# A change to a kernel

A Trainium2 kernel in Tile. Each change is traced through the code before it is run; then its result is given, and at the end why.

## The inputs

From the reference program:

~~~python
D_MODEL = 1024
BATCH = 1
SEQ = 512
DEPTH = 2
D_MIX = D_MODEL
W_GROUP = D_MIX // 4
HEAD_DIM = 64
ROT_DIM = HEAD_DIM // 4
ROPE_THETA = 500000.0
Q_BLOCK = 128
EPS = 1e-6
DSA_HEADS = W_GROUP // HEAD_DIM
IDX_HEADS = 8
IDX_DIM = 32
IDX_ROT = IDX_DIM // 4
DSA_TOPK = 256
NSA_HEADS = W_GROUP // HEAD_DIM
CMP_LEN = 32
CMP_STRIDE = 16
SLC_BLOCK = 64
SLC_TOPN = 16
WINDOW = 512
CONV_WIDTH = 3
POOL_GROUPS = 4
POOL_WINDOWS = (2, 4, 8, 16)
POOL_CH = W_GROUP // POOL_GROUPS
D_IN = sum(w for _, w in IN_SPLITS)
kernel_name = "hybrid_parallel_dsa_nsa_conv_pool"
take_rows = jax.vmap(lambda a, i: a[i])
_drawn_inputs = setup_inputs
def setup_inputs(seed: int = 0) -> dict:
    key = jax.random.key(seed)
    ks = jax.random.split(key, 11)
    f32 = jnp.float32
    x = jax.random.normal(ks[0], (BATCH, SEQ, D_MODEL), f32)
    norm_w = 1.0 + 0.1 * jax.random.normal(ks[1], (DEPTH, D_MODEL), f32)
    w_in = jax.random.normal(ks[2], (DEPTH, D_MODEL, D_IN), f32) * D_MODEL ** -0.5
    w_out = jax.random.normal(ks[3], (DEPTH, D_MIX, D_MODEL), f32) * D_MIX ** -0.5
    conv_w = jax.random.normal(ks[4], (DEPTH, CONV_WIDTH, W_GROUP), f32) * CONV_WIDTH ** -0.5
    pe_cmp = 0.02 * jax.random.normal(ks[5], (DEPTH, CMP_LEN, HEAD_DIM), f32)
    w_cmp_k = jax.random.normal(ks[6], (DEPTH, CMP_LEN * HEAD_DIM, HEAD_DIM), f32) * (CMP_LEN * HEAD_DIM) ** -0.5
    w_cmp_v = jax.random.normal(ks[7], (DEPTH, CMP_LEN * HEAD_DIM, HEAD_DIM), f32) * (CMP_LEN * HEAD_DIM) ** -0.5
    pool_w = jax.random.normal(ks[8], (DEPTH, POOL_GROUPS, POOL_CH, POOL_CH), f32) * POOL_CH ** -0.5
    pool_scale = 1.0 + 0.1 * jax.random.normal(ks[9], (DEPTH, W_GROUP), f32)
    final_norm_w = 1.0 + 0.1 * jax.random.normal(ks[10], (D_MODEL,), f32)
    return {"x": x, "norm_w": norm_w, "w_in": w_in, "w_out": w_out, "conv_w": conv_w,
            "pe_cmp": pe_cmp, "w_cmp_k": w_cmp_k, "w_cmp_v": w_cmp_v, "pool_w": pool_w,
            "pool_scale": pool_scale, "final_norm_w": final_norm_w}
def setup_inputs(seed=0):
    import zlib
    import numpy as np
    out = dict(_drawn_inputs(seed))
    spreads = {}
    factors = {'pe_cmp': 8.0}
    for name, (base, spread) in spreads.items():
        noise = np.random.default_rng([zlib.crc32(name.encode()), seed]).standard_normal(out[name].shape)
        drawn = base * np.exp(spread * noise) if base else spread * noise
        out[name] = __import__('jax').numpy.asarray(drawn.astype(out[name].dtype))
    for name, factor in factors.items():
        out[name] = (out[name] * factor).astype(out[name].dtype)
    return out
~~~

## The kernel

This version passes the check below. Parts that the changes do not touch are left out, as marked.

~~~python
import inspect
import re
from contextlib import ExitStack
import numpy as np
import concourse.bass as bass
import concourse.tile as tile
from concourse import mybir
from concourse._compat import with_exitstack
F32 = mybir.dt.float32
F32R = mybir.dt.float32r
BF16 = mybir.dt.bfloat16
AF = mybir.ActivationFunctionType
OP = mybir.AluOpType
AX = mybir.AxisListType
PSUM = bass.MemoryType.PSUM
P = 128
T = 512
NT = T // P
DM = 1024
KC = DM // P
DEPTH = 2
HD = 64
NH = 4
IH = 8
ID = 32
TOPK = 128
BIG = 10
# ... lines 28 to 35 stand in the diff
    def cs(pos, half):
        inv = (500000.0 ** (-np.arange(half) / half)).astype(np.float32)
        ang = (pos.astype(np.float32)[:, None] * inv[None, :]).astype(np.float64)
        c, s = np.cos(ang).astype(np.float32), np.sin(ang).astype(np.float32)
        return np.concatenate([c, c, -s, s], axis=1)
    for i in range(NT):
        pos = i * P + np.arange(P)
        tb[:, TB64 + 32 * i : TB64 + 32 * i + 32] = cs(pos, 8)
        tb[:, TB32 + 16 * i : TB32 + 16 * i + 16] = cs(pos, 4)
    tb[:32, TBC : TBC + 32] = cs(16 * np.arange(32) + 31, 8)
    for j in range(2):
        for h in range(2):
            w = (2, 4, 8, 16)[2 * j + h]
            rows = slice(64 * h, 64 * h + 64)
            tb[rows, TBN + 16 * j : TBN + 16 * j + 16] = 1.0 / np.minimum(np.arange(16) + 1, w)
            tb[rows, TBW + j] = 1.0 / w
    return tb
class View:
# ... lines 54 to 62 left out
    def bitcast(self, dt):
        return self._then(self.idx, "bitcast", (dt,), {})
    def to_broadcast(self, shape):
        return self._then(np.broadcast_to(self.idx, shape), "to_broadcast", (shape,), {})
    def rearrange(self, pattern, **sizes):
        def sides(s):
            return [t.strip("()").split() for t in re.findall(r"\([^)]*\)|\S+", s)]
        left, right = (sides(s) for s in pattern.split("->"))
        dims = {}
        for names, size in zip(left, self.shape):
            known = [sizes.get(n) for n in names]
            rest = size // int(np.prod([k for k in known if k]))
            dims.update((n, k if k else rest if len(names) > 1 else size) for n, k in zip(names, known))
        flat = [n for names in left for n in names]
        a = self.idx.reshape([dims[n] for n in flat])
        a = a.transpose([flat.index(n) for names in right for n in names])
        a = a.reshape([int(np.prod([dims[n] for n in names])) for names in right])
        return self._then(a, "rearrange", (pattern,), sizes)
    def region(self):
        n = self.tile.n
        rows = self.idx.reshape(self.idx.shape[0], -1)
        hit = np.zeros(n, bool)
        hit[rows[0] % n] = True
        return int(rows[0, 0]) // n, int(rows[-1, 0]) // n + 1, int.from_bytes(np.packbits(hit).tobytes(), "big")
# ... lines 87 to 93 left out
class Tile:
# ... lines 95 to 104 left out
    def real(self):
        if self.made is None:
# ... lines 107 to 109 left out
class Place:
    def __init__(self, pool, tag, bufs):
        self.pool, self.tag, self.bufs = pool, tag, bufs
# ... lines 113 to 115 left out
    def safe(self, t):
        for k, y in enumerate(self.waiting):
            if y is t:
                return True
            live = sum(1 for h in self.holds if h is not None and h.last >= y.first)
# ... lines 121 to 123 left out
    def tile(self, shape, dtype, name):
        t = Tile(self, shape, dtype, name)
        return t.view
# ... lines 127 to 139 left out
        self.tape, self.eng, self.real = tape, eng, real
# ... lines 141 to 144 left out
START = {"PE": 0, "DVE": 0, "ACT": 800, "POOL": 750, "SP": 800}
# ... lines 146 to 175 left out
class Tape:
# ... lines 177 to 183 left out
                        (("PE", nc.tensor), ("DVE", nc.vector), ("ACT", nc.scalar), ("POOL", nc.gpsimd),
                         ("SP", nc.sync))}
    def tile(self, pool, shape, dtype, name, tag, bufs=1):
        if tag not in self.places:
            self.places[tag] = Place(pool, tag, bufs)
        return self.places[tag].tile(shape, dtype, name)
    def staged(self, fn):
# ... lines 191 to 206 left out
    def record(self, eng, name, args, kw):
# ... lines 208 to 217 left out
        op.before = {}
# ... lines 219 to 228 left out
        for views, writes in ((op.ins, False), (op.outs, True)):
            for v in views:
                r0, r1, bits = v.region()
# ... lines 232 to 261 left out
    def cost(self, op):
# ... lines 263 to 269 left out
        if op.name == "dma_start":
            run = 4 * int(out.shape[-1] if out is not None else n)
            rows = n * (out.shape[0] if out is not None else P) * 4 // run
# ... lines 273 to 336 left out
    def schedule(self):
# ... lines 338 to 342 left out
        order = []
# ... lines 344 to 379 left out
        while len(order) < len(ops):
# ... lines 381 to 408 left out
            order.append(op)
            stale.add(e)
            for t in op.tiles:
                pl = t.place
                if t.slot is None:
# ... lines 414 to 425 left out
            for o in op.behind:
                o.left -= 1
                o.ready = max(o.ready, s + (occ if e == "PE" else op.dur + OWN[e]) if o.eng == e else s + op.seen + o.late)
# ... lines 429 to 432 left out
        return order
# ... lines 434 to 440 left out
    def play(self):
        order = self.schedule()
        for op in order:
            if op.group:
                op.kw["start"] = op.kw["stop"] = False
        for run, flag in ((order, "start"), (order[::-1], "stop")):
# ... lines 447 to 451 left out
        for op in order:
# ... lines 453 to 457 left out
def trunk(ctx: ExitStack, tc: tile.TileContext, x, norm_w, w_in, w_out, conv_w, pe_cmp, w_cmp_k, w_cmp_v,
          pool_w, pool_scale, final_norm_w, table, out):
    tape = Tape(tc.nc)
    x = x[0]
    out = out[0]
    V, S, G, PE, SP = (tape.engines[e] for e in ("DVE", "ACT", "POOL", "PE", "SP"))
    class Pool:
        def __init__(self, name, bufs, space=bass.MemoryType.SB):
            self.name, self.bufs = name, bufs
            self.real = ctx.enter_context(tc.tile_pool(name=name, bufs=1, space=space))
        def tile(self, shape, dtype, name, tag=None, bufs=None):
            return tape.tile(self, shape, dtype, name, tag or name, bufs or self.bufs)
# ... lines 470 to 472 left out
    wk = Pool("wk", 2)
    sm = Pool("sm", 4)
# ... lines 475 to 477 left out
    def nm(s):
        uid[0] += 1
        return f"{s}_{uid[0]}"
    def bank(tag, bufs):
        return pp.tile([P, 512], F32, name=nm(tag), tag=tag, bufs=bufs)
    def f(ap):
        return ap.bitcast(F32)
    def lo(eng, dst, src, hi):
        eng.tensor_sub(dst, src, f(hi))
    def load_w(src, segs, early=None, start=False):
        n = sum(c for _, c in segs)
        stage = res.tile([P, KC, 384], F32, name=nm("ws"), tag=early) if early else None
        @tape.staged
        def part(h):
            if early:
                st = stage[:, 2 * h : 2 * h + 2, :]
            else:
                st = wp.tile([P, 2, 384], F32, name=nm("st"), tag="st", bufs=4)
            o = 0
            for c0, c in segs:
                SP.dma_start(
                    st[:, :, o : o + c],
                    src[h * 256 : (h + 1) * 256, c0 : c0 + c].rearrange("(k p) c -> p k c", p=P))
                o += c
            if start:
                first_loads(h)
            wh = wp.tile([P, 2, 384], F32R, name=nm("wh"), tag="wh", bufs=6)
            wl = wp.tile([P, 2, 384], F32R, name=nm("wl"), tag="wl", bufs=6)
            S.activation(wh[:, :, :n], st[:, :, :n], AF.Copy)
            for k in range(2):
                lo(V if start and k else G, wl[:, k, :n], st[:, k, :n], wh[:, k, :n])
            return [(wh[:, k, :], wl[:, k, :]) for k in range(2)]
        return Weights(part, 2)
    def load_half(src, b, homes):
        @tape.staged
        def part(k):
            st = wp.tile([P, T], F32, name=nm("st"), tag="st", bufs=4)
            SP.dma_start(st, src[k * P : (k + 1) * P, half(b)])
            hi, lw = homes(k)
            S.activation(hi, st, AF.Copy)
            lo(G, lw, st, hi)
            return [(hi, lw)]
# ... lines 520 to 526 stand in the diff
            rh, rl = (v[:, c0 : c0 + n] for v in w[k])
            st, sp = k == order[0], k == order[-1]
# ... lines 529 to 534 stand in the diff
        for k in range(KC):
            lh, ll = (v[:, c0 : c0 + P] for v in w[k])
            PE.matmul(ps, lh, act[0][:, k, :], start=k == 0, stop=False)
            PE.matmul(ps, lh, act[1][:, k, :], start=False, stop=False)
            PE.matmul(ps, ll, act[0][:, k, :], start=False, stop=k == KC - 1)
        return ps
    def half(b):
        return slice(b * T, (b + 1) * T)
    def x_tile():
        return [wk.tile([P, T], F32, name=nm("x"), tag="big", bufs=BIG) for _ in range(2)]
    @tape.staged
    def load_x(xt, src, i):
        for b in range(2):
            SP.dma_start(xt[b], src[i * P : (i + 1) * P, half(b)])
    @tape.staged
    def load_g(eng, row):
        g = [wk.tile([P, T], F32, name=nm("g"), tag="rl", bufs=2) for _ in range(2)]
        for b in range(2):
# ... lines 553 to 559 stand in the diff
    V.memset(ident, 0.0)
    G.affine_select(ident, ident, pattern=[[-1, P]], compare_op=OP.not_equal, fill=1.0, base=0, channel_multiplier=1)
    @tape.staged
    def warm():
        idle = bank("tr", 3)
        for _ in range(WARM):
            PE.transpose(idle[:, :P], ident, ident)
    warm()
    @tape.staged
    def spread():
        pg = bank("tr", 3)
        PE.transpose(pg[:, 0:KC], g_row, ident[0:KC, 0:KC])
        g_col = res.tile([P, KC], F32, name="g_col", tag="sgb")
        V.tensor_copy(g_col, pg[:, 0:KC])
        g = [bank("s", 2) for _ in range(2)]
        for k in range(KC):
            PE.transpose(g[k // 4][:, k % 4 * P : (k % 4 + 1) * P], g_col[:, k : k + 1].to_broadcast([P, P]), ident)
        return g
    g_first = spread()
    tab = const.tile([P, TBL], F32, name="tab")
    mask = const.tile([P, T], F32, name="mask")
    hide = const.tile([P, P], F32, name="hide")
    cbias = const.tile([P, NT, 32], F32, name="cbias")
# ... lines 583 to 588 left out
        return t[:, :, 0], t
    mhalf = const.tile([P, 1], F32, name="mhalf")
    G.memset(mhalf, -0.5)
    far = const.tile([P, 1], F32, name="far")
    G.memset(far, -NEG)
    cw = const.tile([P, DEPTH, 3, 2], F32, name="cw")
    psc = const.tile([P, DEPTH, 2], F32, name="psc")
    gcol = const.tile([P, DEPTH - 1, KC], F32, name="gcol")
    pw = [const.tile([P, DEPTH, 2, P], F32R, name=f"pw{s}") for s in range(2)]
    e_spread = [const.tile([P, NH, P], F32R, name=f"es{s}") for s in range(2)]
# ... lines 599 to 605 stand in the diff
            G.memset(mask, 0.0)
            G.affine_select(mask[:, 384:], mask[:, 384:], pattern=[[-1, P]], compare_op=OP.is_ge, fill=NEG, base=0,
                            channel_multiplier=1)
    @tape.staged
    def late_constants():
        G.memset(cbias, 0.0)
        G.memset(cval, 1.0)
        G.memset(hide, 0.0)
        G.affine_select(hide, hide, pattern=[[-1, P]], compare_op=OP.is_ge, fill=-NEG, base=0, channel_multiplier=1)
        G.affine_select(cbias, cbias, pattern=[[P, NT], [-16, 32]], compare_op=OP.is_ge, fill=NEG, base=-31,
                        channel_multiplier=1)
        G.affine_select(cval, cval, pattern=[[-16, 32]], compare_op=OP.is_ge, fill=0.0, base=-31, channel_multiplier=1)
        for t_ in guarded:
            G.memset(t_[:, :, 1:2], 1.0e-30)
        for t_ in e_spread:
            for o_ in range(2):
                G.memset(f(t_)[HD * o_ : HD * o_ + HD, 1 - o_ :: 2, :], 0.0)
    @tape.staged
    def channel_constants():
        st = wp.tile([P, DEPTH, 2, P], F32, name=nm("st"), tag="st", bufs=4)
        G.memset(st, 0.0)
        for l in range(DEPTH):
            for j in range(2):
                SP.dma_start(cw[:, l, :, j], conv_w[l, :, j * P : (j + 1) * P].rearrange("t p -> p t"))
                for h in range(2):
                    SP.dma_start(st[64 * h : 64 * h + 64, l, j, 64 * h : 64 * h + 64], pool_w[l, 2 * j + h])
# ... lines 632 to 634 left out
        S.activation(pw[0], st, AF.Copy)
        lo(G, pw[1], st, pw[0])
    def mean_sq(xp, acc, last=True):
        junk = wk.tile([P, T], BF16, name=nm("junk"), tag="acc", bufs=3)
        ss = sm.tile([P, 1], F32, name=nm("ss"), tag="ss", bufs=10)
        if last and acc is not None:
            V.tensor_tensor_reduce(out=junk[:, : xp.shape[-1]], in0=xp, in1=xp, scale=1.0 / DM, scalar=acc, op0=OP.mult,
                                   op1=OP.add, accum_out=ss)
            return ss
        S.activation(junk[:, : xp.shape[-1]], xp, AF.Square, scale=DM**-0.5, accum_out=ss)
# ... lines 645 to 651 stand in the diff
            V.tensor_tensor_reduce(out=junk[b], in0=xt[b], in1=xt[b], scale=1.0 / DM, scalar=part[0] if b else EPS,
                                   op0=OP.mult, op1=OP.add, accum_out=part[b])
        ms = part[1]
        G.tensor_tensor(ms, ms, mhalf, OP.pow)
        y = norm_out()
        @tape.staged
        def quarter(q):
            b, c = q // 2, slice(q % 2 * 256, q % 2 * 256 + 256)
            V.scalar_tensor_tensor(y[b][:, c], xt[b][:, c], ms, g[b][:, c], op0=OP.mult, op1=OP.mult)
            ps = bank("tr", 3)
            for j in range(2):
# ... lines 663 to 669 stand in the diff
            quarter(q)
    def norm_out():
        return [wk.tile([P, T], F32, name=nm("xn"), tag=t, bufs=NT) for t in ("qa", "qb")]
    def rms(xt, g, ms=None):
        if ms is None:
            for b in range(2):
                ms = mean_sq(xt[b], ms, False)
        G.tensor_tensor(ms, ms, mhalf, OP.pow)
        y = norm_out()
        for b in range(2):
            if g is None:
                S.activation(y[b], xt[b], AF.Copy, scale=ms)
            else:
                V.scalar_tensor_tensor(y[b], xt[b], ms, g[b], op0=OP.mult, op1=OP.mult)
        return y
    @tape.staged
    def norm_tile(i, xt, g, hT, ms=None, col=None):
        xn = rms(xt, g, ms)
        ts = slice(i * P, (i + 1) * P)
        for b in range(2):
            ps = bank("tr", 3)
            for c in range(4):
                PE.transpose(ps[:, c * P : (c + 1) * P], xn[b][:, c * P : (c + 1) * P], ident)
            p3 = ps.rearrange("p (c t) -> p c t", c=4)
            if col is not None:
                V.tensor_mul(p3, p3, col[:, 4 * b : 4 * b + 4, None].to_broadcast([P, 4, P]))
            S.activation(hT[0][:, 4 * b : 4 * b + 4, ts], p3, AF.Copy)
# ... lines 697 to 703 stand in the diff
        eng.tensor_mul(t1, z[:, :, 0:r], bc(0, r))
        eng.tensor_mul(t2[:, :, 0:half], z[:, :, half:r], bc(r, half))
        eng.tensor_mul(t2[:, :, half:r], z[:, :, 0:half], bc(r + half, half))
        eng.tensor_add(z[:, :, 0:r], t1, t2)
    def pipeline(tasks, depth=4):
        active = []
        more = True
        while more or active:
            if more and len(active) < depth:
                t = next(tasks, None)
                if t is None:
                    more = False
                else:
                    active.append(t)
            active = [t for t in active if next(t, t) is not t]
# ... lines 719 to 725 stand in the diff
        win = w_in[l]
        def tk(i):
# ... lines 728 to 746 stand in the diff
                q = qiT[j // 2][:, j % 2, :, :]
                r = slice(ID * j, ID * j + ID)
# ... lines 749 to 755 stand in the diff
            for h in range(IH):
                ps = bank("s", 2)
                PE.matmul(ps[:, :n], qiT[h % 4 // 2][0:96, h % 2, h // 4, :], kiT[:, :n], start=True, stop=True)
                S.activation(ps[:, :n], ps[:, :n], AF.Relu)
                V.scalar_tensor_tensor(a[:, :n], ps[:, :n], wi[i][:, h : h + 1],
                                       a[:, :n] if h else mask[:, T - n :], op0=OP.mult, op1=OP.add)
                if h == 3:
                    yield
        @tape.staged
        def topk(i):
            n = P * (i + 1)
            a = acc[i][:, :n]
            m8 = sm.tile([P, 8], F32, name=nm("m8"), tag="m8", bufs=2)
# ... lines 769 to 771 left out
            S.activation(a, a, AF.Relu, scale=1.0e-8, bias=far)
        qT = {}
        kTA = [res.tile([P, T], F32R, name=nm("kTA"), tag=f"kTA{s}") for s in range(2)]
        vA = res.tile([P, NT, P], F32R, name=nm("vA"), tag="vA")
        kTB = [res.tile([P, 2, 32 + T], F32R, name=nm("kTB"), tag=f"kTB{s}") for s in range(2)]
        vB = res.tile([P, NT, 2, P], F32R, name=nm("vB"), tag="vB")
        gate = {}
        def stack_q(m, i, pq):
            q = wk.tile([P, NH, P], F32R, name=nm("q" + m), tag="q" + m, bufs=NT)
            p3 = pq[:, 0 : 2 * P].rearrange("p (a t) -> p a t", a=2)
            for e in range(2):
                r, o = slice(HD * e, HD * e + HD), slice(HD - HD * e, P - HD * e)
                S.activation(q[r, e::2, :], p3[r], AF.Copy)
# ... lines 785 to 817 stand in the diff
            ps = bank("mm", 2)
            lin_tok(ps, hT, i, w, 0, 268)
            yield
            kv = ps[:, 0:256].rearrange("p (b s d) -> p b s d", b=2, s=2)
            z = wk.tile([P, P], F32, name=nm("z"), tag="ph", bufs=3)
            S.activation(z.rearrange("p (b d) -> p b d", b=2), kv[:, :, 0, :], AF.Copy)
            S.activation(vB[:, i, :, 0:HD], kv[:, :, 1, :], AF.Copy)
            lo(V, vB[:, i, :, HD:P], kv[:, :, 1, :], vB[:, i, :, 0:HD])
            gt = sm.tile([P, NH, 3], F32, name=nm("gt"), tag="gt", bufs=NT)
            S.activation(gt.rearrange("p h b -> p (h b)"), ps[:, 256:268], AF.Tanh, scale=0.5)
            G.tensor_scalar(gt, gt, 1.0, 0.5, op0=OP.add, op1=OP.mult)
            gate[i] = gt
            rope(G, z.rearrange("p (h d) -> p h d", d=HD), 2, 8, tab[:, TB64 + 32 * i : TB64 + 32 * i + 32])
            yield
            pk = bank("tr", 3)
            PE.transpose(pk[:, 0:P], z, ident)
            kh, kl = (kTB[s][:, :, 32 + i * P : 32 + (i + 1) * P] for s in range(2))
            for b in range(2):
                r, o = slice(HD * b, HD * b + HD), slice(HD - HD * b, P - HD * b)
                for rows in (r, o):
                    S.activation(kh[rows, b, :], pk[r, 0:P], AF.Copy)
                for rows in (r, o):
                    lo(V, kl[rows, b, :], pk[r, 0:P], kh[r, b, :])
# ... lines 841 to 853 stand in the diff
            for a in range(2):
                PE.transpose(pq[:, a * P : (a + 1) * P], z[:, a * P : (a + 1) * P], ident)
            stack_q("b", i, pq)
        kcT = [kTB[s][:, 1, 0:32] for s in range(2)]
        for s in range(2):
            G.memset(f(kTB[s][:, 0, 0:32]), 0.0)
        vc = res.tile([P, P], F32R, name=nm("vc"), tag="vc")
        @tape.staged
        def compress(w):
            ps = lin_ch(hT, w, 0)
            pe = sm.tile([P, 16], F32, name=nm("pe"), tag="pe", bufs=1)
            for s in range(2):
                SP.dma_start(pe[HD * s : HD * s + HD], pe_cmp[l, 16 * s : 16 * s + 16, :].rearrange("t d -> d t"))
            us = []
            for s in range(2):
                u = wk.tile([P, T], F32, name=nm("u"), tag="cd", bufs=4)
                r = ps[HD * s : HD * s + HD, :]
                S.activation(u[0:HD, :], r, AF.Copy)
                S.activation(u[HD:P, 0:496], r[:, 16:512], AF.Copy)
                G.memset(u[HD:P, 496:512], 0.0)
                u3 = u.rearrange("p (n t) -> p n t", t=16)
                G.tensor_add(u3, u3, pe[:, None, :].to_broadcast([P, 32, 16]))
                us.append(u)
            return us
        @tape.staged
        def compressed(us):
            wts = []
            for q in range(2):
                for wsrc in (w_cmp_k, w_cmp_v):
                    wt = wp.tile([P, 8, HD], F32, name=nm("st"), tag="st", bufs=4)
                    for b in range(2):
                        r0 = b * 1024 + q * 512
                        SP.dma_start(wt[HD * b : HD * b + HD],
                                     wsrc[l, r0 : r0 + 512, :].rearrange("(t d) e -> d t e", d=HD))
                    wts.append(wt)
            pc = bank("tr", 3)
            before = None
            for t in range(16):
                for s in range(2):
                    op = PE.matmul(pc[32 * s : 32 * s + 32, 0:HD], us[s][:, t::16], wts[2 * (t // 8) + s][:, t % 8, :],
# ... lines 894 to 897 left out
            z = wk.tile([32, 2, HD], F32, name=nm("zc"), tag="om", bufs=1)
            S.activation(z, pc[0:32, None, 0:HD].to_broadcast([32, 2, HD]), AF.Copy)
            S.activation(vc[32:HD, 0:HD], pc[32:HD, 0:HD], AF.Copy)
            lo(V, vc[32:HD, HD:P], pc[32:HD, 0:HD], vc[32:HD, 0:HD])
            S.activation(vc[0:32], f(vc[32:HD]), AF.Copy)
            S.activation(vc[HD:P], f(vc[0:HD]), AF.Copy)
            rope(G, z, 2, 8, tab[0:32, TBC : TBC + 32], rows=32)
            pk = bank("tr", 3)
            PE.transpose(pk[:, 0:32], z.rearrange("p a d -> p (a d)"), ident[0:32, 0:32])
            S.activation(kcT[0], pk[:, 0:32], AF.Copy)
            lo(V, kcT[1], pk[:, 0:32], kcT[0])
        sg = {}
        @tape.staged
        def gates(m, j, w, c0):
            ps = lin_ch(hT, w, c0)
            if j == 0:
                sg[m] = res.tile([P, 2, T], F32, name=nm("sg"), tag="sg" + m)
            S.activation(sg[m][:, j, :], ps, AF.Tanh, scale=0.5)
            V.scalar_tensor_tensor(sg[m][:, j, :], sg[m][:, j, :], 1.0, ps, op0=OP.add, op1=OP.mult)
        @tape.staged
        def probs(m, i, kT, bias, gcol, cmp=None, sc=None):
# ... lines 919 to 922 left out
            big = [wk.tile([P, per, T // per], F32, name=nm("pb"), tag="big", bufs=BIG) for _ in range(NH // per)]
            pb = [big[h // per][:, h % per, :n] for h in range(NH)]
            mn = sm.tile([P, NH], F32, name=nm("mn"), tag="mn")
            rs, rg = sums()
            @tape.staged
            def head(h):
                p = pb[h]
                ps = bank("s", 2)
                PE.matmul(ps[:, : c + n], qT[m, i][:, h, :], kT[0][:, : c + n], start=True, stop=False)
                PE.matmul(ps[:, : c + n], qT[m, i][:, h, :], kT[1][:, : c + n], start=False, stop=True)
                if sc is not None:
                    o = sc[:, 32 * h : 32 * h + 32]
                    PE.matmul(o, qT[m, i][:, h, :], kcT[0], start=True, stop=False)
                    PE.matmul(o, qT[m, i][:, h, :], kcT[1], start=False, stop=True)
                if cmp:
                    cmp(h, ps[:, 0:32])
                V.tensor_tensor_reduce(out=p, in0=ps[:, c : c + n], in1=bias, scale=-0.125 if gcol else 0.125, scalar=3.0e38,
                                       op0=OP.add, op1=OP.min, accum_out=mn[:, h : h + 1])
                S.activation(p, p, AF.Exp, scale=-1.0, bias=mn[:, h : h + 1], accum_out=rs[:, h : h + 1])
            for h in range(NH):
                head(h)
            rs = sm.tile([P, NH], F32, name=nm("rs"), tag="rs")
            inverse(rs, rg)
            for h in range(NH):
                p = pb[h]
                if gcol is None:
                    G.tensor_scalar(p, p, rs[:, h : h + 1], 0.0, op0=OP.mult, op1=OP.add)
                else:
                    G.tensor_scalar(p, p, rs[:, h : h + 1], gate[i][:, h, gcol : gcol + 1], op0=OP.mult, op1=OP.mult)
            return pb
        @tape.staged
        def probs_joint(cmp):
            pb = [[], []]
            mn = [sm.tile([P, NH], F32, name=nm("mn"), tag="mn") for _ in range(2)]
            both = [sums() for _ in range(2)]
            rs = [r for r, _ in both]
            for b in range(2):
                big = [wk.tile([P, 2, T // 2], F32, name=nm("pb"), tag="big", bufs=BIG) for _ in range(2)]
                pb[b] = [big[h // 2][:, h % 2, :P] for h in range(NH)]
            @tape.staged
            def head(h):
                ps = bank("s", 2)
                p3 = ps[:, 0:320].rearrange("p (b n) -> p b n", b=2)
                PE.matmul(p3, qT["b", 0][:, h, :], kTB[0][:, :, 0:160], start=True, stop=False)
                PE.matmul(p3, qT["b", 0][:, h, :], kTB[1][:, :, 0:160], start=False, stop=True)
                cmp(h, p3[:, 1, 0:32])
                for b in (1, 0):
                    p = pb[b][h]
                    V.tensor_tensor_reduce(out=p, in0=p3[:, b, 32:160], in1=mask[:, T - P :], scale=-0.125, scalar=3.0e38,
                                           op0=OP.add, op1=OP.min, accum_out=mn[b][:, h : h + 1])
# ... lines 973 to 988 left out
        def pv(po, pb, i, vt, first, last):
            @tape.staged
            def keys(k):
# ... lines 992 to 994 left out
                ph = wk.tile([P, T], F32R, name=nm("ph"), tag="ph", bufs=3)
# ... lines 996 to 1021 left out
        def att_b(i):
# ... lines 1023 to 1025 left out
            mx = sm.tile([P, NH], F32, name=nm("mx"), tag="mx", bufs=2)
            @tape.staged
            def cmp(h, sc):
                V.tensor_add(e[:, h, :], sc, cbias[:, i, :])
            po = bank("pv", 1)
            if i == 0:
                pb = probs_joint(cmp)
                pv(po, pb[1], i, lambda k: vB[:, k, 1, :], True, False)
                cmp_probs(i, e, mx)
                pv(po, pb[0], i, lambda k: vB[:, k, 0, :], False, False)
# ... lines 1036 to 1039 left out
            sc = None if joint else bank("tr", 3)
            pb = probs("b", i, [k[:, 1, 0 if joint else 32 :] for k in kTB], mask[:, T - n :], 2,
                       cmp if joint else None, sc)
            if not joint:
                V.tensor_add(e, sc[:, 0:P].rearrange("p (h n) -> p h n", h=NH),
                             cbias[:, i, None, :].to_broadcast([P, NH, 32]))
            pv(po, pb, i, lambda k: vB[:, k, 1, :], True, False)
            cmp_probs(i, e, mx)
            att_rest(i, e, es, po)
        @tape.staged
        def cmp_probs(i, e, mx):
            V.tensor_reduce(mx, e, axis=AX.X, op=OP.max)
            G.tensor_sub(e, e, mx[:, :, None].to_broadcast([P, NH, 32]))
            S.activation(e, e, AF.Exp, scale=0.125)
            if i == 0:
                G.tensor_mul(e, e, cval[:, None, :].to_broadcast([P, NH, 32]))
            rs, rg = sums()
            V.tensor_reduce(rs, e, axis=AX.X, op=OP.add)
            inverse(mx, rg)
            G.tensor_mul(mx, mx, gate[i][:, :, 0])
            G.tensor_mul(e, e, mx[:, :, None].to_broadcast([P, NH, 32]))
        def att_rest(i, e, es, po):
            n = P * (i + 1)
            pb = probs("b", i, [k[:, 0, 32:] for k in kTB], mask[:, T - n :], 1)
            pv(po, pb, i, lambda k: vB[:, k, 0, :], False, False)
            cmp_pv(i, e, es, po)
            finish("b", i, po, 2)
        @tape.staged
        def cmp_pv(i, e, es, po):
            el = wk.tile([P, NH, 2, 32], F32, name=nm("el"), tag="om", bufs=1)
            S.activation(el[:, :, 0, :].bitcast(F32R), e, AF.Copy)
            G.tensor_sub(el[:, :, 1, :], e, el[:, :, 0, :])
            pt = bank("tr", 3)
            for c in range(2):
                PE.transpose(pt[:, c * P : (c + 1) * P], el[:, 2 * c : 2 * c + 2].rearrange("p h s n -> p (h s n)"), ident)
            p3 = pt[:, 0 : 2 * P].rearrange("p (c t) -> p c t", c=2)
            for o in range(2):
                r = slice(HD * o, HD * o + HD)
                S.activation(es[r, o::2, :], p3[r], AF.Copy)
            PE.matmul(po, vc, es.rearrange("p h t -> p (h t)"), start=False, stop=True)
        def cd(s="cd"):
            return wk.tile([P, T], F32, name=nm(s), tag="cd", bufs=4)
        def mixed(c, y):
            S.activation(mT[0][:, c, :], y, AF.Copy)
            lo(V, mT[1][:, c, :], y, mT[0][:, c, :])
        def silu2(ps, t, y):
            S.activation(t, ps, AF.Tanh, scale=0.5)
            V.scalar_tensor_tensor(y, t, 1.0, ps, op0=OP.add, op1=OP.mult)
        y_c = {}
        @tape.staged
        def conv(j, w):
            pb = lin_ch(hT, w, 0)
            b = cd()
            S.activation(b, pb, AF.Copy, scale=0.5)
            p = lin_ch(hT, w, P)
            u = cd()
            S.activation(u, p, AF.Copy)
            p = lin_ch(hT, w, 2 * P)
            V.tensor_mul(p, u, p)
            y = cd()
            S.activation(y, p, AF.Copy, scale=cw[:, l, 2, j : j + 1])
            V.scalar_tensor_tensor(y[:, 1:], p[:, : T - 1], cw[:, l, 1, j : j + 1], y[:, 1:], op0=OP.mult, op1=OP.add)
            yp = bank("tr", 3)
            S.activation(yp[:, 0:2], y[:, 0:2], AF.Copy)
            V.scalar_tensor_tensor(yp[:, 2:], p[:, : T - 2], cw[:, l, 0, j : j + 1], y[:, 2:], op0=OP.mult, op1=OP.add)
            V.tensor_mul(b, yp, b)
            y_c[j] = b
        @tape.staged
        def conv_gate_pool(j, w):
            ps = lin_ch(hT, w, 0)
# ... lines 1110 to 1113 left out
            ps = lin_ch(hT, w, P)
            u, a, b = cd(), cd(), cd()
            S.activation(u, ps, AF.Copy, scale=0.5)
# ... lines 1117 to 1119 left out
            al, up, dn = slice(0, P), slice(HD, P), slice(0, HD)
            shift_add(a, u, 1, al)
            if j == 0:
                shift_add(b, a, 2, up)
            else:
                shift_add(b, a, 2, al)
                shift_add(a, b, 4, al)
                shift_add(b, a, 8, up)
            pb = bank("tr", 3)
            S.activation(pb[dn], a[dn], AF.Copy)
            S.activation(pb[up], b[up], AF.Copy)
            V.tensor_mul(pb[:, 0:16], pb[:, 0:16], tab[:, TBN + 16 * j : TBN + 16 * j + 16])
            V.tensor_sub(pb[:, 0:16], pb[:, 0:16], u[:, 0:16])
            V.scalar_tensor_tensor(pb[:, 16:], pb[:, 16:], tab[:, TBW + j : TBW + j + 1], u[:, 16:], op0=OP.mult,
                                   op1=OP.subtract)
            ah, al_ = (wk.tile([P, T], F32R, name=nm("ap"), tag="cd", bufs=4) for _ in range(2))
            S.activation(ah, pb, AF.Copy)
            lo(V, al_, pb, ah)
            ps = lin_ch(hT, w, 2 * P)
            silu2(ps, b, b)
            pm = bank("tr", 3)
            PE.matmul(pm, pw[0][:, l, j, :], ah, start=True, stop=False)
            PE.matmul(pm, pw[0][:, l, j, :], al_, start=False, stop=False)
# ... lines 1143 to 1165 stand in the diff
        mT += [res.tile([P, KC, T], F32R, name=nm("mT"), tag=f"mT{s}") for s in range(2)]
        w = load_w(win, [(B_KC, P), (A_GATE, 256)])
        cmp_in = compress(w)
        gates("a", 0, w, P)
        gates("a", 1, w, 2 * P)
        compressed(cmp_in)
        if l == 0:
            channel_constants()
        w = load_w(win, [(B_GATE, 256)])
        gates("b", 0, w, 0)
# ... lines 1176 to 1185 left out
        w = load_w(win, [(C_B, P), (C_B + 256, P), (C_B + 512, P)])
        conv(0, w)
        att_a(2)
        w = load_w(win, [(C_B + P, P), (C_B + P + 256, P), (C_B + P + 512, P)])
        conv(1, w)
        w = load_w(win, [(C_GATE + P, P), (C_GATE + P + 256, P), (C_GATE + P + 512, P)])
        conv_gate_pool(1, w)
        w = load_w(win, [(C_GATE, P), (C_GATE + 256, P), (C_GATE + 512, P)])
        conv_gate_pool(0, w)
        att_a(3)
        xn = [x_tile() for _ in range(NT)]
        for i in range(NT):
            load_x(xn[i], xsrc, i)
        ms = [None] * NT
        fin = l + 1 == DEPTH
        g = load_g(SP, final_norm_w[None, :]) if fin else None
        y = [norm_out() if fin else None for _ in range(NT)]
        @tape.staged
        def out_tile(i, w, b):
            n = T // 2 if fin and b and i == NT - 1 else T
            for c in range(0, T, n):
                ps = bank("mm", 2)
                lin_tok(ps, mT, i, w, c, n, KORD)
# ... lines 1209 to 1215 left out
        @tape.staged
        def store(i):
# ... lines 1218 to 1221 left out
            G.tensor_tensor(ms[i], ms[i], mhalf, OP.pow)
            V.tensor_scalar(y[i][0], y[i][0], ms[i], None, op0=OP.mult)
            SP.dma_start(out[i * P : (i + 1) * P, half(0)], y[i][0])
            S.activation(y[i][1], y[i][1], AF.Copy, scale=ms[i])
            S.dma_start(out[i * P : (i + 1) * P, half(1)], y[i][1])
        def home(pool, tag, bufs=1):
            return pool.tile([P, T], F32R, name=nm("w"), tag=tag, bufs=bufs)
        def homes_0(k):
            if k in KORD[6:]:
                return home(wk, "cd", 4), home(wk, "cd", 4)
            return home(wp, "wh", 6), home(wp, "wl", 6)
        spare = {}
        def homes_1(k):
# ... lines 1235 to 1239 left out
            if j < 4:
                return [home(res, t) for t in (("kTA0", "kTA1"), ("vA", "kiT"))[j - 2]]
            return home(wp, "wh", 6), home(wp, "wl", 6)
        for b, homes in enumerate((homes_0, homes_1)):
            w = load_half(w_out[l], b, homes)
            if b and not fin:
                w_next = first_group(l + 1)
                hT_next = new_hT()
            for i in range(NT):
                out_tile(i, w, b)
                if b:
                    store(i)
                    if i and not fin:
                        norm_tile(i - 1, xn[i - 1], None, hT_next, ms[i - 1], gcol[:, l, :])
        if not fin:
            norm_tile(NT - 1, xn[NT - 1], None, hT_next, ms[NT - 1], gcol[:, l, :])
# ... lines 1256 to 1265 stand in the diff
    with tc.manual_schedule():
        tape.play()
_INS = ["x", "norm_w", "w_in", "w_out", "conv_w", "pe_cmp", "w_cmp_k", "w_cmp_v", "pool_w", "pool_scale",
        "final_norm_w"]
_OUTS = [((1, 512, 1024), "float32")]
def kernel(**inputs):
    import concourse.bacc as _bacc
    from concourse.bass_utils import run_bass_kernel_spmd as _run
    nc = _bacc.Bacc("TRN2", target_bir_lowering=False, num_devices=1, dynamic_dma_scratch_size=1024)
# ... lines 1275 to 1287 left out
~~~

## The check

Each version is built for the chip and then run in the instruction-level simulator with its race detector on. The run must end, and the outputs must be finite and agree with the reference within bounds. A version can fail by a data race, a semaphore race, a deadlock, NaN or inf, wrong values, a read of memory that it has not written, or a refusal by the build. The simulator fills memory that was never written with NaN and refuses most reads of bytes that still belong to an earlier tile. Tile gives a tile its slot at its first write; tiles of one tag take their slots in the order in which the code first writes them, while other ready work may be reordered; a deadlock over slots is found when the kernel is built.

## Change 1, to the kernel above

~~~diff
--- before.py
+++ after.py
@@ -28,8 +28,9 @@
 WARM = 40
 NEG = -1.0e30
 MARK = -3.0e38
+FIRST = (1, 2, 0, 3)
 EPS = 1.0e-6
-A_Q, A_V, A_QI, A_KI, A_GATE, B_Q, B_KC, B_KS, B_GATE, C_B, C_GATE = 0, 320, 384, 640, 680, 936, 1192, 1320, 1588, 1844, 2612
+A_Q, A_QI, A_GATE, B_Q, B_KC, B_KS, B_GATE, C_B, C_GATE = 0, 384, 680, 936, 1192, 1320, 1588, 1844, 2612
 TB64, TB32, TBC, TBN, TBW, TBL = 0, 128, 192, 224, 256, 258
 def shape_table():
     tb = np.zeros((P, TBL), np.float32)
@@ -520,7 +521,7 @@
         return Weights(part, 1)
     KORD = (4, 5, 6, 7, 0, 1, 2, 3)
     @tape.staged
-    def lin_tok(ps, act, i, w, c0, n, order=range(KC)):
+    def lin_tok(ps, act, i, w, c0, n, order=range(KC), beside=(None,)):
         ts = slice(i * P, (i + 1) * P)
         order = list(order)
         for k in order:
@@ -529,6 +530,13 @@
             PE.matmul(ps[:, :n], act[0][:, k, ts], rh, start=st, stop=False)
             PE.matmul(ps[:, :n], act[0][:, k, ts], rl, start=False, stop=False)
             PE.matmul(ps[:, :n], act[1][:, k, ts], rh, start=False, stop=sp)
+            if beside[0] is not None:
+                w2, c2, n2 = beside
+                rh, rl = (v[:, c2 : c2 + n2] for v in w2[k])
+                o = ps[:, n : n + n2]
+                PE.matmul(o, act[0][:, k, ts], rh, start=st, stop=False)
+                PE.matmul(o, act[0][:, k, ts], rl, start=False, stop=False)
+                PE.matmul(o, act[1][:, k, ts], rh, start=False, stop=sp)
     @tape.staged
     def lin_ch(act, w, c0):
         ps = bank("mm", 2)
@@ -553,7 +561,7 @@
             eng.dma_start(g[b], row[:, half(b)].to_broadcast([P, T]))
         return g
     xt0 = [x_tile() for _ in range(NT)]
-    load_x(xt0[0], x, 0)
+    load_x(xt0[FIRST[0]], x, FIRST[0])
     g_row = res.tile([KC, P], F32, name="g_row", tag="sga")
     S.dma_start(g_row, norm_w[0].rearrange("(k p) -> k p", p=P))
     ident = const.tile([P, P], F32, name="ident")
@@ -599,7 +607,7 @@
     x1d = dp.tile([T, DM], F32, name="x1d")
     def first_loads(h):
         if h:
-            load_x(xt0[h], x, h)
+            load_x(xt0[FIRST[h]], x, FIRST[h])
         if h == 1:
             SP.dma_start(tab, table)
         if h == 3:
@@ -645,7 +653,7 @@
         G.tensor_scalar(ss, ss, 1.0, EPS if acc is None else acc, op0=OP.mult, op1=OP.add)
         return ss
     @tape.staged
-    def norm_first(xt, g, hT):
+    def norm_first(i, xt, g, hT):
         part = [sm.tile([P, 1], F32, name=nm("ss"), tag="ss", bufs=10) for _ in range(2)]
         junk = [wk.tile([P, T], BF16, name=nm("junk"), tag="acc", bufs=3) for _ in range(2)]
         for b in range(2):
@@ -663,7 +671,7 @@
                 o = c.start + j * P
                 PE.transpose(ps[:, j * P : (j + 1) * P], y[b][:, o : o + P], ident)
             p3 = ps[:, 0:256].rearrange("p (c t) -> p c t", c=2)
-            hi, lw = (h[:, 2 * q : 2 * q + 2, 0:P] for h in hT)
+            hi, lw = (h[:, 2 * q : 2 * q + 2, i * P : (i + 1) * P] for h in hT)
             S.activation(hi, p3, AF.Copy)
             lo(V, lw, p3, hi)
         for q in range(4):
@@ -697,7 +705,7 @@
             lo(V, hT[1][:, 4 * b : 4 * b + 4, ts], p3, hT[0][:, 4 * b : 4 * b + 4, ts])
     def rope(eng, z, n, half, tb, rows=P):
         r = 2 * half
-        t1, t2 = (sm.tile([P, 80], F32, name=nm(t), tag=t, bufs=2) for t in ("r1", "r2"))
+        t1, t2 = (sm.tile([P, 96], F32, name=nm(t), tag=t, bufs=2) for t in ("r1", "r2"))
         t1, t2 = (t[:rows, : n * r].rearrange("p (n r) -> p n r", r=r) for t in (t1, t2))
         def bc(a, m):
             return tb[:, a : a + m][:, None, :].to_broadcast([rows, n, m])
@@ -719,7 +727,7 @@
     def new_hT():
         return [res.tile([P, KC, T], F32R, name=nm("hT"), tag=f"hT{s}") for s in range(2)]
     def first_group(l):
-        return load_w(w_in[l], [(A_Q, 320), (A_KI, 40)], start=l == 0)
+        return load_w(w_in[l], [(A_QI, 296)], start=l == 0)
     def layer(l, hT, w_first, norm):
         xsrc = x if l == 0 else x1d
         mT = []
@@ -728,19 +736,34 @@
             return slice(i * P, (i + 1) * P)
         kiT = res.tile([96, T], F32R, name=nm("kiT"), tag="kiT")
         wi = {}
+        qx = {}
         acc = {}
+        def index_key(z):
+            kk = z[:, ID : 4 * ID]
+            hi = kk.bitcast(F32R)
+            S.activation(hi.rearrange("p (a d) -> p a d", d=ID)[:, 0::2, :],
+                         z[:, None, 0:ID].to_broadcast([P, 2, ID]), AF.Copy)
+            G.tensor_sub(kk[:, ID : 2 * ID], z[:, 0:ID], kk[:, 0:ID])
+            return kk
+        def index_rope(z, n, i):
+            rope(G, z.rearrange("p (h d) -> p h d", d=ID), n, 4, tab[:, TB32 + 16 * i : TB32 + 16 * i + 16])
         @tape.staged
         def group_idx(i, w):
             ps = bank("mm", 2)
-            lin_tok(ps, hT, i, w, 0, 256)
+            lin_tok(ps, hT, i, w, 0, 296)
             yield
-            z = wk.tile([P, 256], F32, name=nm("z"), tag="ph", bufs=3)
-            S.activation(z, ps[:, :256], AF.Copy)
-            rope(G, z.rearrange("p (h d) -> p h d", d=ID), IH, 4, tab[:, TB32 + 16 * i : TB32 + 16 * i + 16])
+            z = wk.tile([P, 384], F32, name=nm("z"), tag="ph", bufs=3)
+            S.activation(z[:, 0:288], ps[:, 0:288], AF.Copy)
+            wi[i] = sm.tile([P, IH], F32, name=nm("wi"), tag="wi")
+            V.tensor_scalar(wi[i], ps[:, 288:296], 1.0 / 16.0, None, op0=OP.mult)
+            index_rope(z[:, 0:288], IH + 1, i)
+            kk = index_key(z[:, 256:384])
             yield
             pq = bank("tr", 3)
+            PE.transpose(pq[0:96, 2 * P : 3 * P], kk, ident)
             for c in range(2):
                 PE.transpose(pq[:, c * P : (c + 1) * P], z[:, c * P : (c + 1) * P], ident)
+            S.activation(kiT[:, tk(i)], pq[0:96, 2 * P : 3 * P], AF.Copy)
             p3 = pq[:, 0 : 2 * P].rearrange("p (c t) -> p c t", c=2)
             qiT = [wk.tile([P, 2, 2, P], F32R, name=nm("qiT"), tag="big", bufs=BIG) for _ in range(2)]
             for j in range(4):
@@ -749,7 +772,10 @@
                 S.activation(q[0:ID], p3[r], AF.Copy)
                 S.activation(q[ID : 2 * ID], p3[r], AF.Copy)
                 lo(V, q[2 * ID : 3 * ID], p3[r], q[0:ID])
-            yield
+            qx[i] = qiT
+        @tape.staged
+        def index_scores(i):
+            qiT = qx[i]
             n = P * (i + 1)
             a = wk.tile([P, T], F32, name=nm("acc"), tag="acc", bufs=3)
             acc[i] = a
@@ -785,33 +811,31 @@
                 lo(V, q[o, e::2, :], p3[r], q[r, e::2, :])
             qT[m, i] = q
         @tape.staged
-        def group_a(i, w):
+        def group_a(i, w, w_key):
             ps = bank("mm", 2)
-            lin_tok(ps, hT, i, w, 0, 360)
+            lin_tok(ps, hT, i, w, 0, 384, beside=(w_key, 256, ID))
             yield
             z = wk.tile([P, 384], F32, name=nm("z"), tag="ph", bufs=3)
-            zk = sm.tile([P, 1, ID], F32, name=nm("zk"), tag="zk", bufs=2)
-            S.activation(zk[:, 0, :], ps[:, 320:352], AF.Copy)
             S.activation(z[:, 0:320], ps[:, 0:320], AF.Copy)
-            if i:
-                wi[i] = sm.tile([P, IH], F32, name=nm("wi"), tag="wi")
-                V.tensor_scalar(wi[i], ps[:, 352:360], 1.0 / 16.0, None, op0=OP.mult)
-            rope(G, zk, 1, 4, tab[:, TB32 + 16 * i : TB32 + 16 * i + 16])
-            S.activation(z[:, 320:352].bitcast(F32R), zk[:, 0, :], AF.Copy)
-            G.tensor_sub(z[:, 352:384], zk[:, 0, :], z[:, 320:352])
-            rope(G, z[:, 0:320].rearrange("p (h d) -> p h d", d=HD), 5, 8, tab[:, TB64 + 32 * i : TB64 + 32 * i + 32])
+            S.activation(z[:, 320:384], ps[:, 256:320], AF.Copy)
+            S.activation(vA[:, i, 0:HD], ps[:, 320:384], AF.Copy)
+            lo(V, vA[:, i, HD:P], ps[:, 320:384], vA[:, i, 0:HD])
+            if i == 0:
+                zk = wk.tile([P, 4 * ID], F32, name=nm("z"), tag="ph", bufs=3)
+                S.activation(zk[:, 0:ID], ps[:, 384 : 384 + ID], AF.Copy)
+                index_rope(zk[:, 0:ID], 1, i)
+                kk = index_key(zk)
+            rope(G, z.rearrange("p (h d) -> p h d", d=HD), 6, 8, tab[:, TB64 + 32 * i : TB64 + 32 * i + 32])
             yield
             pq = bank("tr", 3)
+            if i == 0:
+                PE.transpose(pq[0:96, 3 * P :], kk, ident)
+                S.activation(kiT[:, tk(i)], pq[0:96, 3 * P :], AF.Copy)
             for a in range(3):
                 PE.transpose(pq[:, a * P : (a + 1) * P], z[:, a * P : (a + 1) * P], ident)
-            dn, up = slice(0, HD), slice(HD, P)
-            S.activation(kiT[64:96, tk(i)], pq[64:96, 2 * P : 3 * P], AF.Copy)
-            S.activation(kiT[dn, tk(i)], pq[up, 2 * P : 3 * P], AF.Copy)
-            for rows in (dn, up):
-                S.activation(kTA[0][rows, tk(i)], pq[dn, 2 * P : 3 * P], AF.Copy, scale=-1.0)
-            for rows in (dn, up):
-                V.scalar_tensor_tensor(kTA[1][rows, tk(i)], pq[dn, 2 * P : 3 * P], -1.0, f(kTA[0][dn, tk(i)]), op0=OP.mult,
-                                       op1=OP.subtract)
+            S.activation(kTA[0][:, tk(i)], pq[:, 2 * P : 3 * P], AF.Copy, scale=-1.0)
+            V.scalar_tensor_tensor(kTA[1][:, tk(i)], pq[:, 2 * P : 3 * P], -1.0, f(kTA[0][:, tk(i)]), op0=OP.mult,
+                                   op1=OP.subtract)
             stack_q("a", i, pq)
         @tape.staged
         def group_bk(i, w):
@@ -841,13 +865,11 @@
         @tape.staged
         def group_bq(i, w):
             ps = bank("mm", 2)
-            lin_tok(ps, hT, i, w, 0, 320)
+            lin_tok(ps, hT, i, w, 0, 256)
             yield
-            S.activation(vA[:, i, 0:HD], ps[:, 256:320], AF.Copy)
-            lo(V, vA[:, i, HD:P], ps[:, 256:320], vA[:, i, 0:HD])
-            z = wk.tile([P, 384], F32, name=nm("z"), tag="ph", bufs=3)
-            S.activation(z[:, 0:256], ps[:, 0:256], AF.Copy)
-            rope(G, z[:, 0:256].rearrange("p (h d) -> p h d", d=HD), 4, 8,
+            z = wk.tile([P, 256], F32, name=nm("z"), tag="ph", bufs=3)
+            S.activation(z, ps[:, 0:256], AF.Copy)
+            rope(G, z.rearrange("p (h d) -> p h d", d=HD), 4, 8,
                  tab[:, TB64 + 32 * i : TB64 + 32 * i + 32])
             yield
             pq = bank("tr", 3)
@@ -1143,23 +1165,26 @@
             PE.matmul(pm, pw[1][:, l, j, :], ah, start=False, stop=True)
             V.scalar_tensor_tensor(pm, pm, psc[:, l, j : j + 1], b, op0=OP.mult, op1=OP.mult)
             mixed(6 + j, pm)
-        def norm_a(i, w):
+        def norm_then(i, task):
             if norm:
                 norm(i)
                 yield
-            yield from group_a(i, w)
+            yield from task
         def projections():
-            for i in range(NT):
-                yield norm_a(i, w_first)
-            w = load_w(win, [(A_QI, 256)], early=None if l else "mT0")
+            for i in (1, 2, 3):
+                yield norm_then(i, group_idx(i, w_first))
+            w = load_w(win, [(A_Q, 384)], early=None if l else "mT0")
+            yield norm_then(0, group_a(0, w, w_first))
             for i in range(1, NT):
-                yield group_idx(i, w)
+                yield index_scores(i)
+            for i in range(1, NT):
+                yield group_a(i, w, None)
             w = load_w(win, [(B_KS, 268)], early=None if l else "mT1")
             for i in range(NT):
                 yield group_bk(i, w)
             if l == 0:
                 late_constants()
-            w = load_w(win, [(B_Q, 256), (A_V, HD)])
+            w = load_w(win, [(B_Q, 256)])
             for i in range(NT):
                 yield group_bq(i, w)
         pipeline(projections())
@@ -1256,10 +1281,10 @@
             return hT_next, w_next, None
     hT0 = new_hT()
     def first_norm(i):
-        if i:
+        if i != FIRST[0]:
             norm_tile(i, xt0[i], g_first, hT0)
         else:
-            norm_first(xt0[0], g_first, hT0)
+            norm_first(i, xt0[i], g_first, hT0)
     st = hT0, first_group(0), first_norm
     for l in range(DEPTH):
         st = layer(l, *st)
~~~

### Trace

1. The diff, hunk by hunk.
- `FIRST` is added. `A_V` and `A_KI` are dropped as names.
- `lin_tok` gains `beside`, a second output in columns `n:n+n2` of the same PSUM bank.
- `load_x` and `first_loads` follow `FIRST`. `norm_first` takes `i` and writes that column block of `hT`.
- The `rope` scratch tags `r1`/`r2` grow from 80 to 96 columns.
- `first_group` loads columns 384:680, 296 wide.
- `index_key`, `index_rope` and `qx` are new. `group_idx` now also makes `wi[i]` and its block of `kiT`. The scores move to `index_scores`.
- `group_a` takes 384 columns plus 32 beside them. It writes `vA`, `kTA` and, for i=0 only, `kiT`.
- `group_bq` shrinks to 256 columns and drops `vA`.
- `projections` is reordered, and `first_norm` follows `FIRST`.

2. Weight columns. `A_QI` = 384 with 296 columns gives 384:640 index queries, 640:672 the index key and 672:680 the head weights. `group_idx` reads 0:288 and 288:296, which matches. `A_Q` with 384 columns gives q 0:256, k 256:320 and v 320:384. The stage tile has 384 columns, so 384 fits exactly. `beside=(w_key, 256, ID)` selects columns 256:288 of the first group, the key. These indices agree.

3. `rope` scratch. The largest call is `group_a`: 6 heads times r=16 gives 96, the new width. `group_idx` uses 9 times 8 = 72. Each `r1`/`r2` slot grows by 64 bytes, which is small.

4. Key layout. `index_key(z[:, 256:384])` takes `kk` = z columns 288:384. `0::2` over three blocks writes hi to blocks 0 and 2, and the subtraction writes lo to block 1. Transposed, `kiT` rows 0:96 are hi, lo, hi. The query side is hi, hi, lo, so the products are the same three as before. All 96 columns are written before `PE.transpose`. GpSimd touches only SBUF there. ACT and DVE read the PSUM parts. This closes.

5. `kTA`. Columns 256:320 are copied to z 256:320 and 320:384, and six heads are roped. The transposed third block holds k in both halves of the partitions, so a single 128-row write replaces the two half writes. `vA` now comes from `ps[:, 320:384]` for every i, before attention. This closes too.

6. First loads. `FIRST` = (1, 2, 0, 3) is a permutation, so every `xt0` is loaded once. `norm_first` is used for i=1 and writes `i * P : (i + 1) * P` = 128:256, and `norm_tile` handles 2, 3 and 0. Every block of `hT` has a writer. The norm of tile 0 is in `norm_then(0, ...)`, ahead of `lin_tok` for that tile.

7. The `beside` accumulation. For i=0, k=0 the printed order is three matmuls into columns 0:384, the first with `start=True`. Three more into 384:416 follow, the first also with `start=True`. Both outputs are in one bank and on the same quadrants. The Trainium skill's PSUM page says a first matmul clears the written-bits of the whole 2 KiB bank over its quadrants. Would k=1 then overwrite 0:384 and lose k=0? With the flags as passed, yes. However, `play` rewrites them: `op.kw["start"] = op.kw["stop"] = False` for grouped ops, followed by a pass over `order` for "start". What forms a group is in left-out lines (447 to 451 and the record code). This fault is possible, not established. The width, 416 of 512 columns, is legal.

8. Does every reader of `kiT` follow its writer? `index_scores(i)` issues `PE.matmul(ps[:, :n], ..., kiT[:, :n], ...)`. For i=1, n=256, so it needs blocks 0 and 1. Block 1 comes from `group_idx(1)` and block 0 only from `group_a(0)`, in its last segment: `S.activation(kiT[:, tk(i)], pq[0:96, 3 * P :], AF.Copy)`. `pipeline` appends one task per trip while fewer than four are active, then steps each once in list order. Layer 0, where each `norm_then` task has segments N, S1, S2, S3:
- Trip 1: idx1 N.
- Trip 2: idx1 S1, idx2 N.
- Trip 3: idx1 S2, idx2 S1, idx3 N.
- Trip 4: idx1 S3 and ends, idx2 S2, idx3 S1, a0 N.
- Trip 5: three are active, so `index_scores(1)` joins. The steps are idx2 S3, idx3 S2, a0 S1, then `index_scores(1)` up to its first `yield` at h == 3.
- Trip 6: a0 S2, and `index_scores(1)` issues heads 4 to 7.
- Trip 7: a0 S3, which writes `kiT[:, 0:128]`.

9. Heads 0 to 3 of `index_scores(1)` are therefore issued in trip 5 and heads 4 to 7 in trip 6, all reading `kiT[:, 0:256]`, while columns 0:128 get their writer in trip 7. `index_scores` has no `yield` ahead of its matmuls. The removed `yield` in `group_idx` stood between transposes and scores. In the old order `group_a(0)` ended at trip 4 and idx1 scored at trip 8.

10. Can the scheduler repair this? `record` sets `op.before` as each op is recorded, from the regions of its views. A read recorded before any write of its bytes gets no edge from that write, while the later write is an overwrite that must follow the read. Reordering cannot put the write first. The body of `staged` is left out, but its functions return values used at once, such as `return ps` in `lin_ch`, so they run as called.

11. What do those bytes hold? `kiT` is tag "kiT" in `res`. Its other user, `homes_1`, comes at the end of the layer. In layer 0 columns 0:128 have never been written, so the simulator has NaN there. Layer 1, with no norm, repeats it: `index_scores(1)` joins in trip 5 and a0 writes `kiT` in trip 6.

12. The other new handoff, `qx`: `qx[1]` is set in trip 4 and read in trip 5. `index_scores(2)` joins in trip 6 and needs `qx[2]`, set in trip 5. `index_scores(3)` cannot join before trip 7, and `qx[3]` is set in trip 6. `wi` has three tiles in four slots. These hold.

13. Weighing. The read of `kiT[:, 0:128]` ahead of its only writer follows from the printed `pipeline` loop and holds on every schedule. It comes in the first layer, before any output. The shared-bank start flags are a second, uncertain fault that would show only as wrong values. The forecast is a failure by a read of never-written memory. NaN in the scores is how that same fault would surface if the read itself were let through.

Verdict before the run: it reads memory that it has not written, or goes out of bounds (chance of passing: 10 in 100).

### Result

The version read memory that it had not written, or went out of bounds.

~~~text
RuntimeError: Attempt to read data for sbuf tensor kiT_15_497 (id: 107) accessed memory that's partially uninitialized
~~~

## Trying a fix

Steps 8 to 10 found it. `kiT_15_497` is the `res` tile named by `nm("kiT")`; 15, 497 and id 107 are labels. "Partially" fits `index_scores(1)`: of `kiT[:, 0:256]`, `group_idx(1)` wrote 128:256, but `group_a(0)` had not yet written 0:128.

~~~diff
--- before.py
+++ after.py
@@ -1171,4 +1171,8 @@
                 yield
             yield from task
+        def scores_then(i):
+            while ("a", 0) not in qT:
+                yield
+            yield from index_scores(i)
         def projections():
             for i in (1, 2, 3):
@@ -1177,5 +1181,5 @@
             yield norm_then(0, group_a(0, w, w_first))
             for i in range(1, NT):
-                yield index_scores(i)
+                yield scores_then(i)
             for i in range(1, NT):
                 yield group_a(i, w, None)
~~~

`stack_q("a", 0, pq)` sets `qT["a", 0]` after `group_a(0)` records its `kiT` write, so scores start in trip 7 of layer 0 and trip 6 of layer 1, behind that task in the list. The wait ends because `group_a(0)` is already active. Query pairs live longer, but three pairs fit ten `big` slots. The main risk left is step 7, the start flags of two outputs in one bank, which rests on left-out lines. Chance of passing: 77 in 100.

The patched version stopped with an error in the simulator.

~~~text
RuntimeError: I-559: start=True matmul into mm_91_550 clears the has_written bits of its PSUM bank on partitions 0-127 while an accumulation group is still open there (no stop=True yet): that group's next start=False matmul would overwrite its partial sums instead of accumulating
~~~

### A second try, on top of the first

The first fault is gone: the uninitialised read of `kiT` no longer shows, and a second fault that it hid now does. The message names `mm_91_550`, an "mm" bank; 91 and 550 are labels, and I-559 is the matmul. `group_a(0)` is the printed caller whose `beside` opens two groups in one "mm" bank. At its first k, three matmuls accumulate into columns 0:384, whose `stop` comes only at the last k; then `beside` starts columns 384:416. Per the Trainium skill's PSUM page that start clears the whole bank's written-bits on all four quadrants. The change's `o = ps[:, n : n + n2]` set this off. The key needs its own bank. Running one group after the other in that bank would rest on a scheduler order that is partly left out.

~~~diff
--- before.py
+++ after.py
@@ -532,7 +532,7 @@
             PE.matmul(ps[:, :n], act[1][:, k, ts], rh, start=False, stop=sp)
             if beside[0] is not None:
-                w2, c2, n2 = beside
+                w2, c2, n2, bank2 = beside
                 rh, rl = (v[:, c2 : c2 + n2] for v in w2[k])
-                o = ps[:, n : n + n2]
+                o = bank2[:, :n2]
                 PE.matmul(o, act[0][:, k, ts], rh, start=st, stop=False)
                 PE.matmul(o, act[0][:, k, ts], rl, start=False, stop=False)
@@ -814,5 +814,6 @@
         def group_a(i, w, w_key):
             ps = bank("mm", 2)
-            lin_tok(ps, hT, i, w, 0, 384, beside=(w_key, 256, ID))
+            pk = bank("mm", 2) if w_key is not None else None
+            lin_tok(ps, hT, i, w, 0, 384, beside=(w_key, 256, ID, pk))
             yield
             z = wk.tile([P, 384], F32, name=nm("z"), tag="ph", bufs=3)
@@ -823,5 +824,5 @@
             if i == 0:
                 zk = wk.tile([P, 4 * ID], F32, name=nm("z"), tag="ph", bufs=3)
-                S.activation(zk[:, 0:ID], ps[:, 384 : 384 + ID], AF.Copy)
+                S.activation(zk[:, 0:ID], pk[:, 0:ID], AF.Copy)
                 index_rope(zk[:, 0:ID], 1, i)
                 kk = index_key(zk)
~~~

Each group now clears only its own bank, so neither start touches the other's sums, whatever order the matmuls take. The new risk is slots: `group_a(0)` holds both "mm" slots until its second segment. In code order `group_idx(3)` has read its bank before that in both layers, and the next "mm" user comes after the key is copied, so a deadlock is unlikely. Another hidden fault remains possible. Chance of passing: 85 in 100.

The patched version passed the check.

The run confirms that the two patches together pass; it was not run on a chip. The run of the first patch had not yet shown that the `kiT` fault was gone, as the second try says: it stopped in the matmuls of `group_a(0)`, and with the wait the scores read `kiT` only after a write that depends on those matmuls. The last run shows it. The separate bank was never run alone. Both cure their faults. The patch gives up the one-bank output of `beside`, and scores now wait for all of `group_a(0)`. A leading `yield` pair in `index_scores` would also order the read by trip count.

## Why change 1 failed

A read gets its edge only from writes recorded before it, so the last segment of `group_a(0)` has to be recorded ahead of the first heads of `index_scores(1)`. The rule comes from the code's trace order and the first message. The original kernel had that order: `group_a(0)` ended in trip 4 and the scores of tile 1 came in trip 8.

The second fault has its own rule: while an accumulation group is open in a bank, no other group may issue a `start=True` matmul there on the same quadrants, even in other columns. It comes from the Trainium skill's PSUM page, and the simulator enforces it. Before the change, the index key was part of the single 360-column output of `group_a`, so there was one group.

On a chip (not run) the matmul would take leftover bytes as keys and could choose wrong tokens, so harm follows from the code.

The trace in hindsight. Steps 8 and 9 decided the first result; the trip counts for both layers, and for the old order, hold on a recount. Step 10 rested on the left-out body of `staged` and on the dependency lines of `record`; the message agrees with it. Step 7's shared-bank doubt was justified: once the read was ordered, the simulator refused a `start=True` matmul into a bank with an open group, so the rewriting in `play` did not remove the conflict. Step 13 expected that fault to show only as wrong values, but the simulator stops on it by name. The patched version gives the key columns their own bank, `pk`. What values the shared bank would have given was not run.

To carry over. When a change reorders tasks in a staged pipeline or moves a producer into another task, count the trip of the last segment that writes each block and compare it with the first segment that reads that block. When it interleaves two accumulation groups, let no `start=True` matmul fall on a bank and quadrant where the other group is open. A bank for each group is the simple way; by the same page, on the chip groups in disjoint columns may also share a bank and quadrant if only the first matmul issued there has `start=True`, but that was not run here in the simulator, which also goes by `stop=True`, as its message shows.
